# A change to a kernel

A Trainium2 kernel in raw Bass. Each change is traced through the code before it is run; then its result is given, and at the end why.

## The inputs

From the reference program:

~~~python
D_MODEL = 1024
BATCH = 1
SEQ = 1024
DEPTH = 1
N_META = 16
HGRN_HEAD_V = 128
HGRN_WIDTH = D_MODEL // 2
HGRN_HEADS = HGRN_WIDTH // HGRN_HEAD_V
HGRN_EXPAND = 128
HGRN_KDIM = HGRN_HEADS * HGRN_EXPAND
CHUNK = 64
POOL_WINDOWS = (2, 4, 8, 16)
POOL_GROUPS = len(POOL_WINDOWS)
POOL_WIDTH = D_MODEL // 2
POOL_GROUP_DIM = POOL_WIDTH // POOL_GROUPS
D_FF = 2816
CONV_WIDTH = 3
EPS = 1e-6
LOG_FLOOR = 1e-30
SPLITS = (HGRN_KDIM, HGRN_KDIM, HGRN_WIDTH, HGRN_WIDTH, POOL_WIDTH, D_MODEL, D_MODEL)
IN_COLS = sum(SPLITS)
ATT_HEADS = 8
ATT_KV_HEADS = 2
ATT_HEAD_DIM = 64
ATT_GROUP = ATT_HEADS // ATT_KV_HEADS
WINDOW = 128
BLOCK = 128
ML_HEADS = 4
ML_HEAD_DIM = 128
ML_CHUNK = 64
CONV_WIDTH_2 = 4
MEM_LEN = 256
X_HEADS = 4
X_HEAD_DIM = 128
N_GROUPS = 4
EXPERTS_PER_GROUP = 8
N_EXPERTS = N_GROUPS * EXPERTS_PER_GROUP
TOP_K = 2
D_EXPERT = 512
MOE_BLOCK = 128
ATT_Q = ATT_HEADS * ATT_HEAD_DIM
ATT_KV = ATT_KV_HEADS * ATT_HEAD_DIM
ML_W = ML_HEADS * ML_HEAD_DIM
def setup_inputs(seed=0):
    out = dict(first_inputs(seed))
    for name, value in second_inputs(seed + 1).items():
        if name != "x":
            out[name + "_2"] = value
    return out
def setup_inputs(seed=0):
    import zlib
    import numpy as np
    out = dict(_drawn_inputs(seed))
    spreads = {}
    factors = {'ffn_conv_b': 3.187,
     'conv_b_2': 7.349,
     'att_sinks_2': 3.051,
     'norm_att_out_2': 5.505,
     'norm_ml_out_2': 5.01,
     'norm_cross_2': 8.0,
     'norm_mem_2': 8.0,
     'norm_ffn_2': 4.099,
     'b_router_group_2': 5.819,
     'b_router_expert_2': 6.589,
     'norm_final_2': 2.815}
    for name, (base, spread) in spreads.items():
        noise = np.random.default_rng([zlib.crc32(name.encode()), seed]).standard_normal(out[name].shape)
        drawn = base * np.exp(spread * noise) if base else spread * noise
        out[name] = __import__('jax').numpy.asarray(drawn.astype(out[name].dtype))
    for name, factor in factors.items():
        out[name] = (out[name] * factor).astype(out[name].dtype)
    return out
~~~

## The kernel

This version passes the check below. Parts that the changes do not touch are left out, as marked.

~~~python
from contextlib import ExitStack
import concourse.bass as bass
from concourse import mybir
F32 = mybir.dt.float32
F32R = mybir.dt.float32r
I32 = mybir.dt.int32
U32 = mybir.dt.uint32
ALU = mybir.AluOpType
ACT = mybir.ActivationFunctionType
AX = mybir.AxisListType
ds = bass.ds
P = 128
D = 1024
KD = D // P
SEQ = 1024
# ... lines 16 to 21 left out
LIVE = SEQ + TAPS - 1
# ... lines 23 to 28 left out
ROWS = SEQ + META
# ... lines 30 to 34 left out
LN_EXP = "natural_log_exp_and_others"
# ... lines 36 to 38 left out
NB = SEQ // P
ML_H = 4
# ... lines 41 to 45 left out
MAXB = 2 * SEQ // P + NE
PAIRS = 63
ROUTER = NG + NE
def sems(ctx, nc, stage, names):
    return [nc.alloc_semaphore(name=f"{stage}_{n}") for n in names.split()]
# ... lines 51 to 54 left out
def buffer(ctx, nc, name, shape, dt=F32, side="left"):
    return ctx.enter_context(nc.sbuf_tensor(name, shape, dt, side=side))
# ... lines 57 to 64 left out
    for name, _, n in VECS:
# ... lines 66 to 71 left out
VEC = vec_columns()
def stage_constants(nc, ctx, A, K, bank):
    rows_in, rows_zero, made, turned, kept = sems(ctx, nc, "c", "rows_in rows_zero made turned kept")
    ident, ones, vec, level, causal, sums_d = (K[n] for n in ("ident", "ones", "vec", "level", "causal", "reset"))
# ... lines 76 to 78 left out
        block = inner.enter_context(nc.Block())
        @block.sync
        def _(sp):
            sp.wait_ge(rows_zero, 1)
            for name, source, n in VECS:
                a = A[source]
                c = VEC[name]
                if name == "norm_att":
                    for e in range(2):
                        sp.dma_start(rows[c % P:c % P + n, c // P, e * DH:(e + 1) * DH],
                                     a[:, e * n * DH:(e + 1) * n * DH].rearrange("o (j d) -> (o j) d", d=DH)).then_inc(rows_in, 16)
                    continue
                v = a.rearrange("o (k p) -> (o k) p", p=P) if len(a.shape) == 2 else a.rearrange("o t (k p) -> (o t k) p", p=P)
                sp.dma_start(rows[c % P:c % P + n, c // P, :], v).then_inc(rows_in, 16)
            sp.wait_ge(rows_in, 16 * len(VECS) + 16)
# ... lines 94 to 128 left out
        def _(pe):
            pe.wait_ge(rows_in, 16 * len(VECS) + 16)
            pe.wait_ge(made, 6)
            for j in range(2):
                pe.transpose(bank[0][:, j * P:(j + 1) * P], rows[:, j, :], ident[:, :]).then_inc(turned, 1)
        @block.vector
        def _(dve):
            dve.memset(K["eps"][:, :], EPS)
            dve.wait_ge(turned, 2)
            dve.tensor_copy(vec[:, :], bank[0][:, 0:2 * P]).then_inc(kept, 1)
def product(pe, out, w, x, c, n, made=None):
    (wh, wl), (xh, xl) = w, x
    tiles = wh.shape[1]
# ... lines 142 to 153 left out
        self.raw = buffer(inner, nc, name + "_w", [P, 2, tiles, P])
# ... lines 155 to 181 left out
def inverse_root(act, sums, out, eps, log_made, made, n=1, at=0, width=D):
    for j, (s, o) in enumerate(zip(sums, out)):
        act.activation(o, s, ACT.Ln, bias=eps, scale=1.0 / width).then_inc(log_made, 1)
    for j, o in enumerate(out):
        act.wait_ge(log_made, at + j + 1)
        act.activation(o, o, ACT.Exp, scale=-0.5).then_inc(made, 1)
def stage_load(nc, ctx, A, K, bank, h0, u, h0_dram):
    (meta_in, x_in0, x_in1, low_turned, high_turned, meta_turned, low_kept, high_kept, sq_made, sq_used, logs, rstd_made, zeroed,
     stored, u_made, u_hi, u_lo) = sems(
# ... lines 191 to 193 left out
    ident, ones, vec, eps = K["ident"], K["ones"], K["vec"], K["eps"]
# ... lines 195 to 198 left out
        sq = buffer(inner, nc, "l_sq", [P, 2, ROWS])
        rstd = buffer(inner, nc, "l_rstd", [P, ROWS])
        y = buffer(inner, nc, "l_normed", [P, 3, ROWS])
        block = inner.enter_context(nc.Block())
        @block.sync
        def _(sp):
            sp.dma_start(mt[:, :], A["meta_tokens"]).then_inc(meta_in, 16)
            with sp.Fori(0, NB // 2) as i:
                for s in range(2):
                    sp.wait_ge(high_turned, free(2 * i + s))
                    sp.dma_start(xs[:, s, :], x[0, ds((2 * i + s) * P, P), :]).then_inc(x_in[s], 16)
            sp.wait_ge(low_kept, ready(NB - 1))
            sp.wait_ge(high_kept, ready(NB - 1))
            sp.wait_ge(zeroed, 1)
            sp.dma_start(h0_dram, h0[:, :, :]).then_inc(stored, 16)
            sp.wait_ge(stored, 16)
# ... lines 215 to 258 left out
        def _(act):
            act.sem_inc(high_kept, 2)
            with act.Fori(0, NB // 2) as i:
                for s in range(2):
                    act.wait_ge(high_turned, ready(2 * i + s))
                    act.copy(h0[:, 4:8, ds((2 * i + s) * P + META, P)],
                             bank[2 * s + 1][:, :].rearrange("p (k t) -> p k t", t=P)).then_inc(high_kept, 1)
            act.wait_ge(low_kept, ready(NB - 1))
            act.wait_ge(high_kept, ready(NB - 1))
            act.wait_ge(zeroed, 1)
            squares(act, h0, ROWS, sq, sq_made, sq_used)
            act.wait_ge(sq_used, ready(KD - 1))
            inverse_root(act, [bank[5 + j][:, 0:n] for j, (c, n) in enumerate(REAL)],
                         [rstd[:, c:c + n] for c, n in REAL], eps[:, 0:1], logs, rstd_made)
            for k in range(KD):
                act.wait_ge(u_made, k + 1)
                act.copy(u[0][:, k, :], y[:, k % 3, :]).then_inc(u_hi, 1)
# ... lines 276 to 286 left out
        raw = buffer(inner, nc, "p_w", [P, 2, KD, P])
# ... lines 288 to 299 left out
        block = inner.enter_context(nc.Block())
# ... lines 301 to 468 left out
    ident, level, reset = K["ident"], K["level"], K["reset"]
# ... lines 470 to 487 left out
        raw = buffer(inner, nc, "g_w", [P, 2, KD, P])
# ... lines 489 to 493 left out
        block = inner.enter_context(nc.Block())
# ... lines 495 to 778 left out
def stage_branches(nc, ctx, A, K, bank, o, sig_d, pool_d, op, pz, z, zh, pooled):
# ... lines 780 to 784 left out
    ones, vec, eps = K["ones"], K["vec"], K["eps"]
# ... lines 786 to 793 left out
    with ExitStack() as inner:
        proj = buffer(inner, nc, "pool_proj", [P, HALF, P])
        raw = buffer(inner, nc, "b_w", [P, 2, HALF, P])
# ... lines 797 to 799 left out
        sq = buffer(inner, nc, "b_sq", [P, 2, 342])
        rstd = buffer(inner, nc, "b_rstd", [P, 2, 342])
        block = inner.enter_context(nc.Block())
        @block.sync
        def _(sp):
# ... lines 805 to 809 left out
            def gates(n):
# ... lines 811 to 909 left out
        def _(dve):
# ... lines 911 to 930 left out
            for g in range(HALF):
                dve.wait_ge(p_hi, g + 1)
                scale = vec[:, VEC["pool_scale"] + g:VEC["pool_scale"] + g + 1]
# ... lines 934 to 973 left out
def stage_project(nc, ctx, A, K, bank, name, weights, tiles_in, x, y, acc, splits, h, h_load, raw, w_in):
    mm, kept, squared, added, h_in0, h_in1 = sems(ctx, nc, name, "mm kept squared added h_in0 h_in1")
# ... lines 976 to 979 left out
    with ExitStack() as inner:
        wt = Weights(ctx, inner, nc, name, tiles_in, mm)
        sq = buffer(inner, nc, name + "_sq", [P, 2, cols])
        block = inner.enter_context(nc.Block())
        @block.sync
        def _(sp):
            for n in range(KD):
                s = n % 2
                wt.load(sp, n, s, w[:, :, n * P:(n + 1) * P])
                if n >= 2:
                    sp.wait_ge(h_in[s], 16 * (n // 2))
                sp.dma_start(h[:, n, :], h_load[:, n, :]).then_inc(h_in[s], 16)
            for e in range(2):
                sp.dma_start(raw[:, e, :, :], ffn_source(A, e)[:, :, 0:P]).then_inc(w_in[e], 16)
            for s in range(2):
                sp.wait_ge(h_in[s], 8 * KD)
# ... lines 996 to 1015 left out
        def _(dve):
            dve.sem_inc(kept, 2)
            with dve.Fori(0, KD // 2) as i:
                for s in range(2):
                    dve.wait_ge(mm, ready(2 * i + s))
                    for j, (c, n) in enumerate(splits):
                        m = dve.tensor_copy(y[:, ds(2 * i + s, 1), c:c + n], bank[ns * s + j][:, 0:n])
                    m.then_inc(kept, 1)
        @block.scalar
        def _(act):
            act.sem_inc(squared, 2)
            def square(n, s):
                act.wait_ge(kept, ready(n))
                act.wait_ge(added, free(n))
                act.activation(sq[:, s, :], y[:, ds(n, 1), 0:cols], ACT.Square).then_inc(squared, 1)
            wt.high(act, 0, 0, 0)
            wt.high(act, 1, 1, 0)
            with act.Fori(0, KD // 2 - 1) as i:
                for s in range(2):
                    wt.high(act, 2 * i + s + 2, s, i + 1)
                    square(2 * i + s, s)
            square(KD - 2, 0)
            square(KD - 1, 1)
            act.preload_act_table_set(LN_EXP)
        @block.gpsimd
        def _(pool):
            pool.sem_inc(added, 2)
            pool.sem_inc(wt.lo_made, 2)
            wt.low(pool, 0, 0)
            wt.low(pool, 1, 1)
            for n in range(KD):
                if n + 2 < KD:
                    wt.low(pool, n + 2, n % 2)
                if n == KD - 1:
                    continue
                pool.wait_ge(squared, ready(n))
                if n == 0:
                    pool.tensor_copy(acc[:, :], sq[:, 0, :]).then_inc(added, 1)
                else:
                    pool.wait_ge(added, ready(n - 1))
                    pool.tensor_tensor(acc[:, :], acc[:, :], sq[:, n % 2, :], ALU.add).then_inc(added, 1)
def stage_ffn(nc, ctx, A, K, bank, y, acc, h, h_store, u, inner_, raw, w_in):
    (hi_g, hi_u, lo_g, lo_u, first_lo, gmm, umm, g_kept, conv1, conv2, conv3, gelu_made, weighed, inner_made, logs, rstd_made, scaled,
     h_made, sq_made, sq_used, u_hi, u_lo, logs2, rstd2, stored) = sems(
# ... lines 1060 to 1062 left out
    vec, ones, eps = K["vec"], K["ones"], K["eps"]
    sources = [ffn_source(A, e) for e in range(2)]
    cw, cb = VEC["conv_w"], VEC["conv_b"]
    gain = [vec[:, VEC["mix_post"] + k:VEC["mix_post"] + k + 1] for k in range(KD)]
    after = [vec[:, VEC["ffn_pre"] + k:VEC["ffn_pre"] + k + 1] for k in range(KD)]
    uh, ul = u
    with ExitStack() as inner:
# ... lines 1070 to 1072 left out
        sq = buffer(inner, nc, "f_sq", [P, 2, LIVE])
        block = inner.enter_context(nc.Block())
        rstd, token = g, acc
        @block.sync
        def _(sp):
            def load(n):
                for e in range(2):
                    sp.wait_ge(lo_made[e], n + 1)
                    sp.dma_start(raw[:, e, :, :], sources[e][:, :, ds(n * P, P)]).then_inc(w_in[e], 16)
            load(1)
            for k in range(0, KD, 2):
                sp.wait_ge(h_made, k + 2)
                sp.dma_start(h_store[:, k:k + 2, :], h[:, k:k + 2, :]).then_inc(stored, 16)
            with sp.Fori(2, KF) as n:
                load(n)
        @block.gpsimd
        def _(pool):
            pool.wait_ge(first_lo, 2)
            pool.sem_inc(lo_g, 2)
            pool.sem_inc(lo_u, 2)
            with pool.Fori(1, KF) as n:
                for e in range(2):
                    pool.wait_ge(hi_made[e], n + 1)
                    pool.tensor_tensor(wl[:, e, :, :], raw[:, e, :, :], wh[:, e, :, :], ALU.subtract).then_inc(lo_made[e], 1)
        @block.tensor
        def _(pe):
# ... lines 1099 to 1109 left out
            def first(e, splits, at, shift, k, done):
# ... lines 1111 to 1167 left out
        def _(dve):
# ... lines 1169 to 1172 left out
            def scale(k):
# ... lines 1174 to 1223 left out
def stage_down(nc, ctx, A, K, bank, hidden, y, acc, h, h_load):
    w0, w1, hi_made, lo_made, used, mm, kept, squared, added, h_in = sems(
# ... lines 1226 to 1230 left out
        raw = buffer(inner, nc, "d_raw", [P, 2, D])
# ... lines 1232 to 1236 left out
        block = inner.enter_context(nc.Block())
        @block.sync
        def _(sp):
            for half in range(2):
                with sp.Fori(0, PAIRS_K) as i:
                    for s in range(2):
                        sp.wait_ge(lo_made, free(KF * half + 2 * i + s))
                        sp.dma_start(raw[:, s, :], w[ds((2 * i + s) * P, P), :]).then_inc(w_in[s], 16)
                if half == 0:
                    sp.dma_start(h[:, :, :], h_load).then_inc(h_in, 16)
            sp.wait_ge(h_in, 16)
# ... lines 1248 to 1329 left out
        def _(pool):
            for half in range(2):
                part = acc[:, half * BANK:(half + 1) * BANK]
                for j in range(KD):
                    n = KD * half + j
                    if n == 2 * KD - 1:
                        continue
                    pool.wait_ge(squared, n + 1)
                    if j == 0:
                        pool.tensor_copy(part, sqs[:, n % 4, :]).then_inc(added, 1)
                    else:
                        pool.wait_ge(added, n)
                        pool.tensor_tensor(part, part, sqs[:, n % 4, :], ALU.add).then_inc(added, 1)
# ... lines 1343 to 1347 left out
def stage_in2(nc, ctx, A, K, bank, y, h, h_store, u, qa, ka, va, qk, vm, og, cols, dist, sinks, rows_d):
    (gin0, gin1, w0, w1, misc, g_hi, g_lo, g_used, gmm, sig_made, g_kept, hi_made, lo_made, mm, taken, conv, conv_used, cleared,
     gates_made, rturned, act_rows, rows, aturned, cols_made, rows_out, made, logs, rstd_made, scaled, h_made, sq_made, sq_used, u_hi, u_lo, logs2,
     rstd2, turned2, rcol_made, stored) = sems(
# ... lines 1352 to 1355 left out
    ident, vec, reset, ones, eps = K["ident"], K["vec"], K["reset"], K["ones"], K["eps"]
    gain = [vec[:, VEC["ffn_post"] + k:VEC["ffn_post"] + k + 1] for k in range(KD)]
# ... lines 1358 to 1364 left out
    with ExitStack() as inner:
        raw = buffer(inner, nc, "i_raw", [P, KD * WIDTHS2[0]])
# ... lines 1367 to 1369 left out
        gb = buffer(inner, nc, "i_gate_bias", [P, 2 * ML_H])
        gt = buffer(inner, nc, "i_gates", [P, NB, 2 * ML_H])
        rcol = buffer(inner, nc, "i_rstd_cols", [P, NB])
        block = inner.enter_context(nc.Block())
# ... lines 1374 to 1378 left out
        rstd, token = va[:, 1:, :].rearrange("p c t -> p (c t)"), ka[:, P:P + SEQ]
        sq = [og[:, 2 * j:2 * j + 2, :].rearrange("p c t -> p (c t)") for j in range(2)]
# ... lines 1381 to 1424 left out
        def _(pool):
            pool.iota(dist[:, 1, :], [[-1, 2 * WIN]], base=WIN, channel_multiplier=1, allow_small_or_imprecise_dtypes=True).then_inc(made, 1)
            pool.wait_ge(made, 1)
            d = dist[:, 1, :]
            pool.affine_select(d, d, [[-1, 2 * WIN]], ALU.is_ge, -NEG, base=WIN, channel_multiplier=1).then_inc(made, 1)
            pool.wait_ge(made, 2)
            pool.affine_select(d, d, [[1, 2 * WIN]], ALU.is_gt, -NEG, base=0, channel_multiplier=-1).then_inc(made, 1)
            pool.wait_ge(made, 3)
            pool.affine_select(dist[:, 0, :], d, [[1, 2 * WIN]], ALU.is_ge, -NEG, base=-WIN, channel_multiplier=0)
        @block.tensor
        def _(pe):
            def wide(n, first=0):
# ... lines 1437 to 1506 left out
        def _(act):
# ... lines 1508 to 1524 left out
            def keep_group(n, c):
                act.wait_ge(gmm, NB * n + c + 1)
                out, first = wide_bank(NB * n + c), 256 if n == 0 else 0
# ... lines 1528 to 1570 left out
        def _(dve):
# ... lines 1572 to 1584 left out
            def scale(k):
# ... lines 1586 to 1689 left out
def stage_mixers(nc, ctx, A, K, bank, qa, ka, va, qk, vm, og, cols, dist, sinks, rows_d, mk, mv, mem_rows, w_in):
# ... lines 1691 to 1701 left out
    ident, ones, vec, eps, causal = (K[n] for n in ("ident", "ones", "vec", "eps", "causal"))
    KEYS = 2 * WIN
    SC = P ** -0.5
    S, T = bank[0:2], bank[2:4]
# ... lines 1706 to 1708 left out
    with ExitStack() as inner:
# ... lines 1710 to 1731 left out
        block = inner.enter_context(nc.Block())
# ... lines 1733 to 1736 left out
        def wide(h):
            return slice(h * VW, h * VW + P + 1)
# ... lines 1739 to 1747 left out
        def _(sp):
            for c in range(NB):
                if c == 2:
                    sp.dma_start(mem_rows[:, :, :], A["mem_2"][0].rearrange("(b p) d -> p b d", p=P)).then_inc(mem_in, 16)
                    sp.dma_start(wk[:, :, :], w_kv[:, :, 0:BANK]).then_inc(wk_in, 16)
                if c == 4:
                    sp.wait_ge(kv_mm, 2)
                    sp.dma_start(wk[:, :, 0:MEM], w_kv[:, :, BANK:BANK + MEM]).then_inc(wv0, 16)
                if c == 6:
                    sp.wait_ge(kv_mm, 4)
                    sp.dma_start(wk[:, :, MEM:BANK], w_kv[:, :, BANK + MEM:2 * BANK]).then_inc(wv1, 16)
                    for n in range(2):
                        load_out2(sp, A, mem_rows[:, n, :], w_in[n], n + 4)
                if c >= 2:
                    sp.wait_ge(state, c)
                sp.dma_start(bc[:, c % 2, :, :], rows_d[c:c + 1, :, :, :].rearrange("a r h t -> a r (h t)").to_broadcast([P, 2, BANK])).then_inc(bc_in[c % 2], 16)
        @block.gpsimd
        def _(pool):
            ones_column = vm[:, :].rearrange("p (c h t) -> p c h t", c=NB, h=ML_H)[:, :, :, P:P + 1]
            pool.memset(ones_column, 1.0).then_inc(v_ones, 1)
            pool.memset(vz[:, :, :, :], 0.0).then_inc(v_wide, 1)
            pool.wait_ge(v_wide, 1)
            for kv in range(2):
                half = slice(kv * DH, (kv + 1) * DH)
                pool.tensor_copy(vz[:, :, kv, half], va[:, :, half]).then_inc(v_wide, 1)
# ... lines 1773 to 1920 left out
        def _(dve):
# ... lines 1922 to 2009 left out
            def scale(n):
# ... lines 2011 to 2151 left out
    to = raw.rearrange("p (k n) -> p k n", k=KD)
# ... lines 2153 to 2156 left out
def stage_out2(nc, ctx, A, K, bank, qa, h, h_load, uh, ul, acc, raw, wh, wl, w_in):
    (w_hi, w_lo, mm, made, u_hi, squared, added, x_hi, x_lo, x_used, first_lo, ha_low, ha_high, hb_low, hb_high) = sems(
        ctx, nc, "wo2", "w_hi w_lo mm made u_hi squared added x_hi x_lo x_used first_lo ha_low ha_high hb_low hb_high")
# ... lines 2160 to 2162 left out
    after = [vec[:, VEC["norm_cross"] + k:VEC["norm_cross"] + k + 1] for k in range(KD)]
# ... lines 2164 to 2172 left out
    with ExitStack() as inner:
        xh, xl = (buffer(inner, nc, "wo2" + n, [P, KD, BANK], F32R) for n in ("_x_hi", "_x_lo"))
        sq = buffer(inner, nc, "wo2_sq", [P, 2, BANK])
        block = inner.enter_context(nc.Block())
# ... lines 2177 to 2282 left out
        def _(pool):
            def low(n):
                pool.wait_ge(w_hi, n + 1)
                pool.tensor_tensor(wl[:, n % 2, :], raw[:, n % 2, :], wh[:, n % 2, :], ALU.subtract).then_inc(w_lo, 1)
            pool.wait_ge(first_lo, 2)
            pool.sem_inc(w_lo, 2)
            for n in range(TILES):
                if n + 2 <= TILES:
                    low(n + 2)
                e, k = divmod(n, KD)
                half = acc[:, e * BANK:(e + 1) * BANK]
                pool.wait_ge(squared, n + 1)
                if k == 0:
                    pool.tensor_copy(half, sq[:, n % 2, :]).then_inc(added, 1)
                else:
                    pool.wait_ge(added, n)
                    pool.tensor_tensor(half, half, sq[:, n % 2, :], ALU.add).then_inc(added, 1)
def stage_cross(nc, ctx, A, K, bank, h, uh, ul, acc, mk, mv, raw, first_hi, first_lo, w_in):
# ... lines 2301 to 2304 left out
    ident, ones, eps = K["ident"], K["ones"], K["eps"]
# ... lines 2306 to 2309 left out
    with ExitStack() as inner:
        later = [buffer(inner, nc, n, [P, 2, D], F32R) for n in ("x_w_hi2", "x_w_lo2")]
# ... lines 2312 to 2319 left out
        block = inner.enter_context(nc.Block())
# ... lines 2321 to 2327 left out
        def _(sp):
            for n in range(2, 8):
                if n >= 3:
                    sp.wait_ge(lo_made, n - 2)
                if n < 4:
                    sp.dma_start(queries(raw[:, n % 2, :]), wq[:, :, n * P:(n + 1) * P]).then_inc(w_in[n % 2], 16)
                else:
                    c = (n - 4) * 2 * P
                    sp.dma_start(outputs(raw[:, n % 2, :]), wo[:, :, c:c + 2 * P]).then_inc(w_in[n % 2], 16)
        @block.gpsimd
        def _(pool):
            for n in range(1, 8):
                pool.wait_ge(hi_made, n)
                pool.tensor_tensor(wl[n % 4], raw[:, n % 2, :], wh[n % 4], ALU.subtract).then_inc(lo_made, 1)
# ... lines 2342 to 2479 left out
        def _(act):
# ... lines 2481 to 2488 left out
            def exponentials(n):
# ... lines 2490 to 2493 left out
                for j in range(XH):
                    act.activation(pr[:, s, j, :], bank[2 * s + j // 2][:, (j % 2) * MEM:(j % 2 + 1) * MEM], ACT.Exp, scale=rstd[:, 2, n:n + 1],
                                   bias=mx[:, s, j:j + 1], accum_out=den[:, s, 0, j:j + 1]).then_inc(exped, 1)
# ... lines 2497 to 2504 left out
            act.activation(rstd[:, 0, :], bank[3][:, 0:NB], ACT.Ln, bias=eps[:, 0:1], scale=1.0 / D).then_inc(logs, 1)
            act.wait_ge(logs, 1)
            act.activation(rstd[:, 1, :], rstd[:, 0, :], ACT.Exp, scale=-0.5).then_inc(rstd_made, 1)
# ... lines 2508 to 2522 left out
RAW, SPLIT = 6, 4
# ... lines 2524 to 2530 left out
def rows_of(h, b):
    return h[:, :, b * P:(b + 1) * P]
def stage_route(nc, ctx, A, K, bank, h, gates, assigned, token, table, xn_d, list_d, raw, pieces_in):
    (w_in, staged, turned, x_kept, lmm, squared, rstd_made, xn_made, stored_a, stored_b, gw, rmm, cnt, iotas, zeroed, zero_stored, scattered, rows, act_rows, slots_made,
     list_in, list_float, list_turned) = sems(
        ctx, nc, "r", "w_in staged turned x_kept lmm squared rstd_made xn_made stored_a stored_b gw rmm cnt iotas zeroed zero_stored scattered rows act_rows slots_made "
        "list_in list_float list_turned")
    ident, ones, vec, eps, lower = (K[n] for n in ("ident", "ones", "vec", "eps", "lower"))
    stored = (stored_a, stored_b)
    BIG = 64.0
    gn = VEC["norm_ffn2"]
    with ExitStack() as inner:
# ... lines 2543 to 2545 left out
        gain = buffer(inner, nc, "r_gain", [P, D])
        sq = buffer(inner, nc, "r_sq", [P, D])
        xn = buffer(inner, nc, "r_xn", [P, 2, D])
        ss = buffer(inner, nc, "r_ss", [P, 3, NB])
# ... lines 2550 to 2556 left out
        before = buffer(inner, nc, "r_before", [P, NB, NE])
# ... lines 2558 to 2572 left out
        block = inner.enter_context(nc.Block())
        @block.sync
        def _(sp):
            sp.dma_start(wr[:, :, 0:NG], A["w_router_group_2"][0].rearrange("(k p) n -> p k n", p=P)).then_inc(w_in, 16)
            sp.dma_start(wr[:, :, NG:ROUTER], A["w_router_expert_2"][0].rearrange("(k p) n -> p k n", p=P)).then_inc(w_in, 16)
            sp.dma_start(br[:, 0:NG], A["b_router_group_2"].to_broadcast([P, NG])).then_inc(w_in, 16)
            sp.dma_start(br[:, NG:ROUTER], A["b_router_expert_2"].to_broadcast([P, NE])).then_inc(w_in, 16)
            sp.dma_start(gain[:, :], A["norm_ffn_2"].to_broadcast([P, D])).then_inc(w_in, 16)
            for n in range(RAW):
                sp.dma_start(raw[:, n, :], expert_piece(A, n // 4, n % 4)).then_inc(pieces_in[n], 16)
            sp.wait_ge(zeroed, 1)
            sp.dma_start(list_d.rearrange("(b p) o -> b (p o)", p=P), empty[:, :]).then_inc(zero_stored, 16)
            with sp.Fori(0, NB // 2) as i:
                for s in range(2):
                    n = 2 * i + s
                    sp.wait_ge(xn_made, n + 1)
                    sp.dma_start(xn_d[ds(n * P, P), :], xn[:, s, :]).then_inc(stored[s], 16)
            sp.wait_ge(stored[0], 8 * NB)
            sp.wait_ge(stored[1], 8 * NB)
# ... lines 2592 to 2594 left out
        def _(pool):
            pool.iota(empty[:, :], [[1, P]], base=2 * SEQ, channel_multiplier=0).then_inc(zeroed, 1)
            pool.iota(iota[:, :], [[1, NE]], base=0, channel_multiplier=0, allow_small_or_imprecise_dtypes=True).then_inc(iotas, 1)
            pool.iota(stepf[:, :], [[1, MAXB]], base=0, channel_multiplier=0, allow_small_or_imprecise_dtypes=True).then_inc(iotas, 1)
            pool.iota(own[:, :], [[P, 2 * NB]], base=0, channel_multiplier=1).then_inc(iotas, 1)
            with pool.Fori(0, NB // 2) as i:
                for s in range(2):
                    pool.wait_ge(lmm, free(2 * i + s))
                    pool.tensor_copy(hs[:, s, :, :], h[:, :, ds((2 * i + s) * P, P)]).then_inc(staged, 1)
            pool.wait_ge(slots_made, 1)
            pool.wait_ge(zero_stored, 16)
            pool.wait_ge(iotas, 3)
            for j in range(2):
                for b in range(NB):
                    pool.indirect_dma_start(out=list_d, out_offset=bass.IndirectOffsetOnAxis(ap=slots[:, j * NB + b:j * NB + b + 1], axis=0),
                                            in_=own[:, j * NB + b:j * NB + b + 1], in_offset=None).then_inc(scattered, 16)
            pool.wait_ge(scattered, 32 * NB)
        @block.tensor
        def _(pe):
            pe.sem_inc(lmm, 2)
# ... lines 2615 to 2631 left out
            pe.transpose(bank[7][:, 0:MAXB], listf[:, :], ident[0:MAXB, 0:MAXB]).then_inc(list_turned, 1)
        @block.scalar
        def _(act):
            act.preload_act_table_set(LN_EXP)
            act.sem_inc(x_kept, 2)
            with act.Fori(0, NB // 2) as i:
                for s in range(2):
# ... lines 2639 to 2644 left out
                    act.wait_ge(squared, n + 1)
                    act.activation(sq[:, :].rearrange("p (k t) -> p k t", t=P), h[:, :, ds(n * P, P)], ACT.Square,
                                   accum_out=ss[:, 0, ds(n, 1)]).then_inc(squared, 1)
            act.wait_ge(squared, NB + 1)
            act.activation(ss[:, 1, :], ss[:, 0, :], ACT.Ln, bias=eps[:, 0:1], scale=1.0 / D).then_inc(squared, 1)
            act.wait_ge(squared, NB + 2)
            act.activation(ss[:, 2, :], ss[:, 1, :], ACT.Exp, scale=-0.5).then_inc(rstd_made, 1)
            act.wait_ge(act_rows, 1)
            act.activation(g4b[:, :, :], g4b[:, :, :], ACT.Exp).then_inc(act_rows, 1)
            act.wait_ge(act_rows, 3)
            act.activation(sm[:, 6, :], sm[:, 6, :], ACT.Exp).then_inc(act_rows, 1)
        @block.vector
        def _(dve):
# ... lines 2658 to 2667 left out
            dve.sem_inc(squared, 1)
# ... lines 2669 to 2726 left out
            for j, oh in enumerate((oh1, oh2)):
# ... lines 2728 to 2730 left out
            for b in range(NB):
                if b >= 2:
                    dve.wait_ge(stored[b % 2], 16 * (b // 2))
                dve.scalar_tensor_tensor(xn[:, b % 2, :].rearrange("p (k j q) -> p j q k", k=KD, j=KD), rows_of(h, b).rearrange("p j (q k) -> p j q k", k=KD),
                                         ss[:, 2, b:b + 1], gain[:, :].rearrange("p (j q k) -> p j q k", j=KD, k=KD), ALU.mult, ALU.mult).then_inc(xn_made, 1)
            extra = MAXB - NE
            then(dve.tensor_copy(tf[:, 0:NE], iota[0:1, :]))
            then(dve.tensor_tensor(big[0:1, 0:extra, :], stepf[0:1, 0:extra].unsqueeze(2).to_broadcast([1, extra, NE]), ex[0:1, 2, :].unsqueeze(1).to_broadcast([1, extra, NE]), ALU.is_ge))
# ... lines 2739 to 2744 left out
            dve.tensor_copy(table[:, :], tf[:, :])
            then(dve.memset(assigned[:, MAXB:MAXB + 2], 0))
            dve.wait_ge(list_in, 16)
            dve.tensor_copy(listf[:, :], lists[:, :]).then_inc(list_float, 1)
# ... lines 2749 to 2761 stand in the diff
        from_ = buffer(inner, nc, "k_from", [P, 2], I32)
        to = buffer(inner, nc, "k_to", [P, 2], I32)
        xg = buffer(inner, nc, "k_rows", [P, 2, D])
        xh = buffer(inner, nc, "k_x_hi", [P, KD, P], F32R)
        xl = buffer(inner, nc, "k_x_lo", [P, KD, P], F32R)
        sg = buffer(inner, nc, "k_silu", [P, BANK])
        hb = buffer(inner, nc, "k_h", [P, BANK])
# ... lines 2769 to 2777 stand in the diff
        def _(sp):
            loops = sp.value_load(table[0:1, PAIRS:PAIRS + 1], min_val=NE // 2 - 1, max_val=MAXB // 2 - 1)
            def load(turn, r, e, j):
                sp.wait_ge(lo_made, RAW * turn + r - RAW + 1)
# ... lines 2782 to 2787 stand in the diff
                last = expert(ds(2 * i + 1, 1))
                for s in range(2):
# ... lines 2790 to 2793 left out
                        load(b + ahead, r, e if j < 4 else last, j)
                    last = e
# ... lines 2796 to 2801 stand in the diff
            loops = pool.value_load(table[0:1, PAIRS:PAIRS + 1], min_val=NE // 2 - 1, max_val=MAXB // 2 - 1)
            def index(g, to_, s, from__, b):
                pool.tensor_copy(to_[:, s:s + 1], from__[:, ds(b, 1)]).then_inc(index_made, 1)
                pool.wait_ge(index_made, g)
            def gather(g, b, s):
                index(g, from_, s, token, b)
                pool.sem_inc(waited, 1)
                pool.wait_ge(waited, 1)
                pool.indirect_dma_start(out=xg[:, s, :], out_offset=None, in_=xn_d,
                                        in_offset=bass.IndirectOffsetOnAxis(ap=from_[:, s:s + 1], axis=0)).then_inc(gathered[s], 16)
            def scatter(g, b, s):
                index(g, to, s, assigned, b)
                pool.wait_ge(y_kept_a, b + 1)
                pool.wait_ge(y_kept_b, b + 1)
                pool.sem_inc(waited, 1)
                pool.wait_ge(waited, 1)
                pool.indirect_dma_start(out=y_d, out_offset=bass.IndirectOffsetOnAxis(ap=to[:, s:s + 1], axis=0),
                                        in_=y[:, s, :], in_offset=None).then_inc(stored[s], 16)
            def end(n, s):
                pool.wait_ge(stored[s], n)
                pool.sem_inc(y_stored, 1)
# ... lines 2823 to 2828 left out
            with pool.Fori(0, loops) as i:
                for s in range(2):
                    b = 2 * i + 2 + s
                    scatter(4 * i + 2 * s + 5, b - 2, s)
                    pool.wait_ge(turned, b + 1)
                    gather(4 * i + 2 * s + 6, b + 2, s)
# ... lines 2835 to 2841 stand in the diff
            pool.wait_ge(ended, 2)
        @block.tensor
        def _(pe):
            loops = pe.value_load(table[0:1, PAIRS:PAIRS + 1], min_val=NE // 2 - 1, max_val=MAXB // 2 - 1)
            def rows(n_in, s):
                pe.wait_ge(gathered[s], 16 * n_in)
                for k in range(KD):
                    m = pe.transpose(bank[k // 4][:, (k % 4) * P:(k % 4 + 1) * P], xg[:, s, k * P:(k + 1) * P], ident[:, :])
                m.then_inc(turned, 1)
            def three(out, hi, lo, q, c, first, last):
                col = slice(c, c + BANK)
                pe.matmul(out, hi, wh[:, q, col], start=first, stop=False)
                pe.matmul(out, hi, wl[:, q, col], start=False, stop=False)
                return pe.matmul(out, lo, wh[:, q, col], start=False, stop=last)
            def widen(turn, r, q, j):
                pe.wait_ge(lo_made, RAW * turn + r + 1)
# ... lines 2858 to 2862 left out
            def narrow(turn, r, q, half):
                pe.wait_ge(lo_made, RAW * turn + r + 1)
                for k in range(2):
                    x = 2 * half + k
                    for c in range(2):
                        m = three(bank[5 + c][:, :], hh[:, x, :], hl[:, x, :], q, k * D + c * BANK, x == 0, x == KE - 1)
# ... lines 2869 to 2918 left out
        def _(act):
            loops = act.value_load(table[0:1, PAIRS:PAIRS + 1], min_val=NE // 2 - 1, max_val=MAXB // 2 - 1)
            def high(turn, r, q, fresh=False):
                n = RAW * turn + r
                act.wait_ge(pieces_in[r], 16 * turn + 16)
# ... lines 2924 to 2926 left out
            def rows_high(b):
                act.wait_ge(turned, b + 1)
                for h in range(2):
                    act.copy(xh[:, KE * h:KE * h + KE, :], tiles(bank[h][:, :])).then_inc(x_hi, 1)
            def hidden_high(b):
                act.wait_ge(hturned, b + 1)
                act.copy(hh[:, :, :], tiles(bank[4][:, :])).then_inc(h_hi, 1)
# ... lines 2934 to 2962 left out
                for s in range(2):
                    body(2 * i + 2 + s, s, (2, 0)[s], True)
# ... lines 2965 to 2970 stand in the diff
            def low(turn, r, q):
                dve.wait_ge(hi_made, RAW * turn + r + 1)
                dve.tensor_tensor(wl[:, q, :], raw[:, r, :], wh[:, q, :], ALU.subtract).then_inc(lo_made, 1)
            def rows_low(b):
                for h in range(2):
                    dve.wait_ge(x_hi, 2 * b + h + 1)
                    half = slice(KE * h, KE * h + KE)
                    dve.tensor_tensor(xl[:, half, :], tiles(bank[h][:, :]), xh[:, half, :], ALU.subtract).then_inc(x_lo, 1)
            def hidden_low(b):
                dve.wait_ge(h_hi, b + 1)
                dve.tensor_tensor(hl[:, :, :], tiles(bank[4][:, :]), hh[:, :, :], ALU.subtract).then_inc(h_lo, 1)
# ... lines 2982 to 2986 left out
            def keep(b, s, n_done):
                dve.wait_ge(used, n_done)
                dve.wait_ge(y_stored, b + 1)
                dve.tensor_copy(y[:, s, BANK:D], bank[6][:, :]).then_inc(y_kept_b, 1)
# ... lines 2991 to 3012 left out
                for s in range(2):
                    body(2 * i + 2 + s, s, (2, 0)[s], True)
# ... lines 3015 to 3074 stand in the diff
def program(nc, A, out):
    h0_d = nc.dram_tensor("h0_scratch", [P, KD, ROWS], F32).ap()
    q_d, k_d, lf_d = (nc.dram_tensor(n, [CHUNKS, P, HALF, P], F32).ap() for n in ("q_scratch", "k_scratch", "lf_scratch"))
# ... lines 3078 to 3081 left out
    h2_d = nc.dram_tensor("h2_scratch", [P, KD, SEQ], F32).ap()
    xn_d = nc.dram_tensor("xn_scratch", [SEQ, D], F32).ap()
    list_d = nc.dram_tensor("slot_assignments", [MAXB * P, 1], I32).ap()
    rows_d = nc.dram_tensor("gate_rows", [NB, 2, ML_H, P], F32).ap()
    y_d = nc.dram_tensor("y_scratch", [2 * SEQ + P, D], F32).ap()
    with ExitStack() as ctx:
        K = constants(ctx, nc)
        bank = [ctx.enter_context(nc.psum_tensor(f"bank{j}", [P, BANK], F32)) for j in range(8)]
        before = nc.snapshot_sems()
        stage_constants(nc, ctx, A, K, bank)
        with ExitStack() as gated:
            o = buffer(gated, nc, "o", [P, HALF, LIVE])
            with ExitStack() as inputs:
                u_pair = tuple(buffer(inputs, nc, n, [P, KD, ROWS], F32R, side="right") for n in ("u_hi", "u_lo"))
                with ExitStack() as tokens:
# ... lines 3097 to 3109 left out
        with ExitStack() as ffn:
            hidden = buffer(ffn, nc, "hidden", [P, KF, SEQ])
            with ExitStack() as squared:
# ... lines 3113 to 3116 left out
                w_in = sems(ctx, nc, "f", "wg_in wu_in")
# ... lines 3118 to 3123 left out
            gates = buffer(ctx, nc, "gates", [P, 2 * NB], side="right")
            assigned = buffer(ctx, nc, "assigned", [P, MAXB + 2], I32, side="right")
            token = buffer(ctx, nc, "token", [P, MAXB + 2], I32, side="right")
            table = buffer(ctx, nc, "table", [1, 64], I32, side="right")
# ... lines 3128 to 3133 left out
            stage_down(nc, ctx, A, K, bank, hidden, y, ka[:, P:P + SEQ], h, h1_d[:, :, TAPS - 1:])
        end_part(nc, before)
        memory = ExitStack()
        with mixers:
# ... lines 3138 to 3142 left out
            with ExitStack() as pair:
                u_pair = [tiles_of(buffer(pair, nc, n, [P, KD, SEQ], F32R)) for n in ("u_mix_hi", "u_mix_lo")]
# ... lines 3145 to 3147 left out
            raw = buffer(memory, nc, "x_w", [P, 2, D])
            w_in = sems(ctx, nc, "x", "w_in0 w_in1")
            stage_mixers(nc, ctx, A, K, bank, qa, ka, va, h, vm, og, cols, dist, sinks, rows_d, mk, mv, raw, w_in)
        with memory:
            uh, ul = (buffer(memory, nc, n, [P, 2, KD, BANK], F32R) for n in ("u_cross_hi", "u_cross_lo"))
            acc = buffer(memory, nc, "stream_squares", [P, SEQ])
            wh, wl = (buffer(memory, nc, n, [P, 2, D], F32R) for n in ("x_w_hi", "x_w_lo"))
            with att:
                stage_out2(nc, ctx, A, K, bank, qa, h, h2_d, uh, ul, acc, raw, wh, wl, w_in)
            stage_cross(nc, ctx, A, K, bank, h, uh, ul, acc, mk, mv, raw, wh, wl, w_in)
        end_part(nc, before)
        with ExitStack() as experts:
# ... lines 3160 to 3167 stand in the diff
        "att_sinks_2", "norm_att_out_2", "norm_ml_out_2", "w_out_2", "norm_cross_2", "norm_mem_2", "w_cq_2", "w_ckv_2",
        "w_co_2", "norm_ffn_2", "w_router_group_2", "b_router_group_2", "w_router_expert_2", "b_router_expert_2",
        "w_e_gate_2", "w_e_up_2", "w_e_down_2", "norm_final_2"]
def kernel(**inputs):
# ... lines 3172 to 3181 left out
    out = nc.dram_tensor("out_0_dram", (1, SEQ, D), F32, kind="ExternalOutput").ap()
# ... lines 3183 to 3185 left out
~~~

## The check

Each version is built for the chip and then run in the instruction-level simulator with its race detector on. The run must end, and the outputs must be finite and agree with the reference within bounds. A version can fail by a data race, a semaphore race, a deadlock, NaN or inf, wrong values, a read of memory that it has not written, or a refusal by the build. The simulator fills memory that was never written with NaN and refuses most reads of bytes that still belong to an earlier tile.

## Change 1, to the kernel above

~~~diff
--- before.py
+++ after.py
@@ -2749,13 +2749,15 @@
             dve.wait_ge(list_turned, 1)
             then(dve.tensor_copy(assigned[:, 0:MAXB], bank[7][:, 0:MAXB]))
             then(dve.tensor_scalar(token[:, :], assigned[:, :], SEQ - 1, None, ALU.bitwise_and))
-def stage_experts(nc, ctx, A, K, bank, assigned, token, table, xn_d, y_d, raw, pieces_in):
+def stage_experts(nc, ctx, A, K, bank, assigned, token, table, xn_d, y_d, raw, pieces_in, h, gates, out):
     (g0, g1, turned, x_hi, x_lo, used, hi_made, lo_made, silu_made, hb_made, hturned, h_hi, h_lo,
      y_kept_a, y_kept_b, s0, s1, index_made, waited, ended, y_stored) = sems(
         ctx, nc, "k", "g0 g1 turned x_hi x_lo used hi_made lo_made silu_made hb_made hturned h_hi h_lo "
         "y_kept_a y_kept_b s0 s1 index_made waited ended y_stored")
     gathered, stored = (g0, g1), (s0, s1)
-    ident = K["ident"]
+    all_stored, gain_in, first, mixed, squared, normed, out_stored = sems(ctx, nc, "o2", "all_stored gain_in first mixed squared normed out_stored")
+    loaded = sems(ctx, nc, "o2", " ".join(f"in{r}" for r in range(RAW)))
+    ident, eps = K["ident"], K["eps"]
     with ExitStack() as inner:
         wh = buffer(inner, nc, "k_w_hi", [P, SPLIT, PIECE], F32R)
         wl = buffer(inner, nc, "k_w_lo", [P, SPLIT, PIECE], F32R)
@@ -2769,9 +2771,16 @@
         hh = buffer(inner, nc, "k_h_hi", [P, KE, P], F32R)
         hl = buffer(inner, nc, "k_h_lo", [P, KE, P], F32R)
         y = buffer(inner, nc, "k_y", [P, 2, D])
+        sq = buffer(inner, nc, "y_sq", [P, D])
+        gain = buffer(inner, nc, "y_gain", [P, D])
+        ss = buffer(inner, nc, "y_ss", [P, 3, NB])
         block = inner.enter_context(nc.Block())
         def tiles(ap):
             return ap.rearrange("p (k t) -> p k t", t=P)
+        def wide(ap):
+            return ap.rearrange("p (k t) -> p k t", t=P)
+        def made(j, b):
+            return wide(raw[:, b % RAW, j * D:(j + 1) * D])
         def turn_of(j):
             return (-1, j + 4) if j < 2 else (0, j - 2)
         @block.sync
@@ -2782,6 +2791,7 @@
                 sp.dma_start(raw[:, r, :], expert_piece(A, e, j)).then_inc(pieces_in[r], 16)
             def expert(b):
                 return sp.value_load(table[0:1, b], min_val=0, max_val=NE - 1)
+            sp.dma_start(gain[:, :], A["norm_final_2"].rearrange("(a d) -> a d", a=1).to_broadcast([P, D])).then_inc(gain_in, 16)
             for n in range(RAW, 10):
                 load(n // RAW, n % RAW, (1, 0)[n >= 8], n - 4)
             with sp.Fori(0, loops) as i:
@@ -2796,6 +2806,16 @@
             last = expert(ds(2 * loops + 1, 1))
             for j in range(2):
                 load(2 * loops + 1, 4 + j, last, 4 + j)
+            sp.wait_ge(all_stored, 2)
+            for b in range(NB):
+                if b >= RAW:
+                    sp.wait_ge(mixed, b - RAW + 1)
+                for j in range(2):
+                    sp.dma_start(raw[:, b % RAW, j * D:(j + 1) * D], y_d[j * SEQ + b * P:j * SEQ + (b + 1) * P, :]).then_inc(loaded[b % RAW], 16)
+            for b in range(NB):
+                sp.wait_ge(normed, b + 1)
+                sp.dma_start(out[0, b * P:(b + 1) * P, :].rearrange("p (k t) -> p k t", t=P), rows_of(h, b)).then_inc(out_stored, 16)
+            sp.wait_ge(out_stored, 16 * NB)
         @block.gpsimd
         def _(pool):
             pool.sem_inc(y_stored, 2)
@@ -2835,7 +2855,9 @@
                     end(16 * i + 16, s)
             for s in range(2):
                 scatter(4 * loops + 5 + s, 2 * loops + s, s)
+            for s in range(2):
                 end(16 * loops + 16, s)
+                pool.sem_inc(all_stored, 1)
             for s in range(2):
                 pool.wait_ge(gathered[s], 16 * loops + 32)
                 pool.sem_inc(ended, 1)
@@ -2965,6 +2987,16 @@
             hidden_high(2 * loops + 1)
             keep(2 * loops, 0, 12 * loops + 10)
             keep(2 * loops + 1, 1, 12 * loops + 12)
+            act.preload_act_table_set(LN_EXP)
+            for b in range(NB):
+                act.wait_ge(mixed, b + 1)
+                if b:
+                    act.wait_ge(squared, 3 * b)
+                act.activation(wide(sq[:, :]), rows_of(h, b), ACT.Square, accum_out=ss[:, 0, b:b + 1]).then_inc(squared, 1)
+                act.wait_ge(squared, 3 * b + 1)
+                act.activation(ss[:, 1, b:b + 1], ss[:, 0, b:b + 1], ACT.Ln, bias=eps[:, 0:1], scale=1.0 / D).then_inc(squared, 1)
+                act.wait_ge(squared, 3 * b + 2)
+                act.activation(ss[:, 2, b:b + 1], ss[:, 1, b:b + 1], ACT.Exp, scale=-0.5).then_inc(squared, 1)
         @block.vector
         def _(dve):
             loops = dve.value_load(table[0:1, PAIRS:PAIRS + 1], min_val=NE // 2 - 1, max_val=MAXB // 2 - 1)
@@ -3015,60 +3047,19 @@
             hidden_low(2 * loops + 1)
             keep(2 * loops, 0, 12 * loops + 10)
             keep(2 * loops + 1, 1, 12 * loops + 12)
-def stage_finish(nc, ctx, A, K, bank, h, gates, y_d, out):
-    a0, a1, b0, b1, gain_in, first, mixed, squared, normed, stored = sems(ctx, nc, "o2", "a0 a1 b0 b1 gain_in first mixed squared normed stored")
-    ga, gb = (a0, a1), (b0, b1)
-    eps = K["eps"]
-    with ExitStack() as inner:
-        ya = buffer(inner, nc, "ya", [P, 2, D])
-        yb = buffer(inner, nc, "yb", [P, 2, D])
-        sq = buffer(inner, nc, "y_sq", [P, D])
-        gain = buffer(inner, nc, "y_gain", [P, D])
-        ss = buffer(inner, nc, "y_ss", [P, 3, NB])
-        block = inner.enter_context(nc.Block())
-        def tiles(ap):
-            return ap.rearrange("p (k t) -> p k t", t=P)
-        @block.sync
-        def _(sp):
-            sp.dma_start(gain[:, :], A["norm_final_2"].rearrange("(a d) -> a d", a=1).to_broadcast([P, D])).then_inc(gain_in, 16)
-            for b in range(NB + 2):
-                if b < NB:
-                    if b >= 2:
-                        sp.wait_ge(mixed, b - 1)
-                    for j, (buf, sem) in enumerate(((ya, ga), (yb, gb))):
-                        sp.dma_start(buf[:, b % 2, :], y_d[j * SEQ + b * P:j * SEQ + (b + 1) * P, :]).then_inc(sem[b % 2], 16)
-                if b >= 2:
-                    sp.wait_ge(normed, b - 1)
-                    sp.dma_start(out[0, (b - 2) * P:(b - 1) * P, :].rearrange("p (k t) -> p k t", t=P), rows_of(h, b - 2)).then_inc(stored, 16)
-            sp.wait_ge(stored, 16 * NB)
-        @block.vector
-        def _(dve):
             def norm(b):
                 dve.wait_ge(squared, 3 * b + 3)
                 if b == 0:
                     dve.wait_ge(gain_in, 16)
-                dve.scalar_tensor_tensor(rows_of(h, b), rows_of(h, b), ss[:, 2, b:b + 1], tiles(gain[:, :]), ALU.mult, ALU.mult).then_inc(normed, 1)
+                dve.scalar_tensor_tensor(rows_of(h, b), rows_of(h, b), ss[:, 2, b:b + 1], wide(gain[:, :]), ALU.mult, ALU.mult).then_inc(normed, 1)
             for b in range(NB):
-                dve.wait_ge(ga[b % 2], 16 * (b // 2 + 1))
-                dve.scalar_tensor_tensor(rows_of(h, b), tiles(ya[:, b % 2, :]), gates[:, b:b + 1], rows_of(h, b), ALU.mult, ALU.add).then_inc(first, 1)
-                dve.wait_ge(gb[b % 2], 16 * (b // 2 + 1))
+                dve.wait_ge(loaded[b % RAW], 32 * (b // RAW + 1))
+                dve.scalar_tensor_tensor(rows_of(h, b), made(0, b), gates[:, b:b + 1], rows_of(h, b), ALU.mult, ALU.add).then_inc(first, 1)
                 dve.wait_ge(first, b + 1)
-                dve.scalar_tensor_tensor(rows_of(h, b), tiles(yb[:, b % 2, :]), gates[:, NB + b:NB + b + 1], rows_of(h, b), ALU.mult, ALU.add).then_inc(mixed, 1)
+                dve.scalar_tensor_tensor(rows_of(h, b), made(1, b), gates[:, NB + b:NB + b + 1], rows_of(h, b), ALU.mult, ALU.add).then_inc(mixed, 1)
                 if b:
                     norm(b - 1)
             norm(NB - 1)
-        @block.scalar
-        def _(act):
-            act.preload_act_table_set(LN_EXP)
-            for b in range(NB):
-                act.wait_ge(mixed, b + 1)
-                if b:
-                    act.wait_ge(squared, 3 * b)
-                act.activation(tiles(sq[:, :]), rows_of(h, b), ACT.Square, accum_out=ss[:, 0, b:b + 1]).then_inc(squared, 1)
-                act.wait_ge(squared, 3 * b + 1)
-                act.activation(ss[:, 1, b:b + 1], ss[:, 0, b:b + 1], ACT.Ln, bias=eps[:, 0:1], scale=1.0 / D).then_inc(squared, 1)
-                act.wait_ge(squared, 3 * b + 2)
-                act.activation(ss[:, 2, b:b + 1], ss[:, 1, b:b + 1], ACT.Exp, scale=-0.5).then_inc(squared, 1)
 def end_part(nc, before):
     nc.clear_and_free_semaphores(nc.allocated_since(before))
     nc.all_engine_barrier()
@@ -3160,8 +3151,7 @@
             raw = buffer(experts, nc, "k_raw", [P, RAW, PIECE], side="right")
             pieces_in = sems(ctx, nc, "k", " ".join(f"piece_in{r}" for r in range(RAW)))
             stage_route(nc, ctx, A, K, bank, h, gates, assigned, token, table, xn_d, list_d, raw, pieces_in)
-            stage_experts(nc, ctx, A, K, bank, assigned, token, table, xn_d, y_d, raw, pieces_in)
-        stage_finish(nc, ctx, A, K, bank, h, gates, y_d, out)
+            stage_experts(nc, ctx, A, K, bank, assigned, token, table, xn_d, y_d, raw, pieces_in, h, gates, out)
 _INS = ["x", "meta_tokens", "mix_norm_pre", "mix_norm_post", "w_in", "hgrn_lower_bounds", "hgrn_out_norm", "w_branch_hgrn",
         "pool_proj", "pool_scale", "w_branch_pool", "w_out", "ffn_norm_pre", "ffn_norm_post", "ffn_w_gate", "ffn_w_up",
         "ffn_conv_w", "ffn_conv_b", "ffn_w_down", "mem_2", "norm_mix_2", "w_in_2", "b_gates_2", "conv_w_2", "conv_b_2",
~~~

### Trace

1. Hunks in order.
- Signature of `stage_experts` gains `h, gates, out`. New semaphores: `all_stored gain_in first mixed squared normed out_stored` and six `loaded`. `eps` comes from `K`.
- New buffers `sq`, `gain` ([P, D]) and `ss` ([P, 3, NB]). New helpers `wide` and `made`.
- SP: `gain` load at the start. At the end it waits `all_stored`, loads `y_d` rows into `raw`, then stores `out`.
- Pool: the last two scatters are issued before both `end` calls, and each `end` is followed by an `all_stored` increment.
- ScalarE: table preload and the Square/Ln/Exp chain appended.
- VectorE: mixing and norm appended, reading `raw` through `made`.
- `stage_finish`, with `ya`, `yb` and its block boundary, is removed. The caller passes the new arguments.

2. Removed boundary. The old `stage_finish` began after the experts block ended, so every expert access was finished. Now the only gate for the `y_d` reads and the `raw` overwrites is `sp.wait_ge(all_stored, 2)`. Four things must lie behind it: all scatters landed, all weight DMAs into `raw` landed, all ScalarE reads of `raw` and all VectorE reads of `raw`.

3. Scatters landed? In the loop, trip i issues one scatter per s, and `end(16 * i + 16, s)` waits for it. Trip 0 gives 16. Trip 7, if it exists, gives 128. After `loops` trips the tail scatter brings `stored[s]` to `16 * loops + 16`, which is what the tail `end` waits for. Each slot has one scatter in flight at a time, so the full count means that the data landed. The Trainium skill says a DMA's semaphore shows landed data only at the full count, and the wait is for the full count. Both slots increment `all_stored` after their waits, so 2 means both.

4. Tail order on Pool: does issuing scatter 1 before `end` 0 break an index count or overwrite an index? The counts are `4 * loops + 5 + s`. The last loop trip uses up to `4*(loops-1) + 2 + 6 = 4*loops + 4`, so the tail continues at 5 and 6. The two scatters use columns `to[:, 0:1]` and `to[:, 1:2]`, and the earlier scatter from each column was awaited by the loop's `end`. Could delaying `end` 0 starve VectorE or ScalarE? `keep(2 * loops + 1, ...)` needs `y_stored` at `2*loops + 2`. The initial `sem_inc(y_stored, 2)` plus 2 per trip already supplies that, so no cycle forms.

5. Is a weight piece still being read in `raw` when SP overwrites it? The last loads are `load(2 * loops + 1, 4 + j, last, 4 + j)`, slots 4 and 5 of turn `2*loops+1`, so 6 * (2*loops + 2) = 12*loops + 12 pieces exist. The last `keep` waits `used` at `12 * loops + 12`, the same count. The PE's `narrow` waits `lo_made >= RAW * turn + r + 1`; for r = 5 on the last turn that is 12*loops + 12, so every `low` read of `raw` is complete. `low` itself waits `hi_made` for the same piece, which covers the ScalarE reads. `high` waits `pieces_in[r]`, which covers the weight DMAs. `scatter` waits `y_kept_a` and `y_kept_b` at b + 1, so the last scatter follows all of this. The PE call sites are left out, but the printed waits and equal counts agree.

6. `raw` slots for the rows. `PIECE` is 2*D, since `narrow` indexes `k * D + c * BANK` with k up to 1. `made(1, b)` ends at 2*D, in range. For b = 0..5 there are fresh slots and `loaded[b]` reaches 32 after two DMAs. b = 6 reuses slot 0 after `mixed >= 1`, and b = 7 slot 1 after `mixed >= 2`. They bring `loaded` to 64, matching `32 * (b // RAW + 1)`. Both VectorE reads are complete at that point: the second carries `mixed`, and it started only after `first >= b + 1`. Two DMAs share the semaphore, but the wait is for their sum, so no partial count can pass.

7. VectorE order. b = 0: `first` 1, `mixed` 1. b = 1: mix, then `norm(0)` waits `squared >= 3`. b = 7: mix, `norm(6)` waits 21, then `norm(7)` waits 24. ScalarE makes 3 increments per block after `mixed >= b + 1`, so the final total is 24. `norm(b)` overwrites `rows_of(h, b)` only after Square has read it. The next mix touches another column range.

8. ScalarE. The Ln and Exp waits chain on `squared`, and `sq` is rewritten only after `squared >= 3 * b`. The preload follows both last `keep` calls, after the expert loop's activations. The set contains exp and ln. Square under this preload was already used in `stage_finish` and `stage_route`.

9. SP deadlock? SP issues all eight loads before any store, needing at most `mixed >= 2`. VectorE reaches that from blocks 0 and 1, whose only waits are on `loaded`, `first`, ScalarE and `gain_in`, and never on a store. The stores then wait `normed` 1..8, and `out_stored` reaches 128 = 16 * NB.

10. Names. `h` is now a parameter, while `rows_high` and `rows_low` use `for h in range(2)`. Those loops are inside their own nested functions, so the outer `h` is untouched in the printed lines. `three` has parameters `out` and `first`, also local. `stored` remains `(s0, s1)`, and the output uses `out_stored`. Some engine body lines are left out and cannot be checked for rebinding.

11. First writes. `gain` is loaded under `gain_in`, awaited before `norm(0)`. `ss` columns are written before use. `gates` and `h` were finished by `stage_route`, whose block precedes this one, and no printed expert line touches either. `y_d` is read over rows 0..2*SEQ-1, the same rows as before.

12. Space. The experts part gains 4096 + 4096 + 96 = 8288 bytes per partition. The printed large buffers are wh and wl 64 KiB, `raw` 48, `h` 32, `xg` 8, `xh`/`xl` 8, `y` 8, and the 2 KiB tiles about 8: 176 KiB. With 8.1 more it is about 184 against roughly 208 usable. The constants' full sizes are left out, but several KiB remain for them. Operands are SBUF only, on VectorE and ScalarE, in the old forms.

13. Weighing. No fault is met in the printed lines. The riskiest new access is the DMA of `y_d` rows into `raw` inside the expert block. It is closed by `sp.wait_ge(all_stored, 2)`, behind the last `keep` at `used >= 12 * loops + 12`. What remains open is the unseen constants' space and the unprinted bodies. The forecast is a pass.

Verdict before the run: it passes the check (chance of passing: 88 in 100).

### Result

The version failed with a data race.

~~~text
RaceCondition: Single-core race (core 0)
WRITE(y_scratch) without proper synchronization with prior op WRITE(y_scratch) that updates k_s0 to 256, but this WRITE only waited on k_s0 >= 240 since its last clear or decrement (91 increments before that are not counted). Both are SDMA packets (numbered per (queue, engine) ring, over the whole run, in the order their producers registered them): prior is packet #80 on SWDGE queue 0 (qPoolDynamic) engine 8; current is packet #81 on SWDGE queue 0 (qPoolDynamic) engine 8: same ring (engine 8), but no packet from #80 up to (not including) #81 carries DMB or WB, and a bit on the later packet its [cut]
Prior Instruction I-15102 :  PL DMACopy out=[dt.float32@y_scratch_set:[[1024, 2176], [1, 1024]]] in=[dt.float32@k_y_set:[[2048, 128], [1, 1024]], dt.int32@k_to_set:[[2, 128], [1, 1]], R[Pool_last_index_15100]] queue=qPoolDynamic mode=Copy oob_is_err=True cce_op=AluOpType.bypass single_packet=False ant_dge_precooked=False  update:S[k_s0]+=16
Current Instruction I-15119 :  PL DMACopy out=[dt.float32@y_scratch_set:[[1024, 2176], [1, 1024]]] in=[dt.float32@k_y_set+1024:[[2048, 128], [1, 1024]], dt.int32@k_to_set+1:[[2, 128], [1, 1]], R[Pool_last_index_15117]] queue=qPoolDynamic mode=Copy oob_is_err=True cce_op=AluOpType.bypass single_packet=False ant_dge_precooked=False  update:S[k_s1]+=16
~~~

## Trying a fix

The message names two Pool scatters that write `y_scratch`: the prior one, I-15102, brings `k_s0` to 256; the current one, I-15119, updates `k_s1` and had only `k_s0 >= 240` behind it. With `loops` = 15, 240 is the last loop trip's `end(16 * i + 16, s)`, and 256 is the tail's `16 * loops + 16`. The added second `for s in range(2):` put both tail scatters before either `end`, so scatter 1 starts while scatter 0 may still be writing. Both cover all of `y_d` as declared, and one ring does not order a write after a write. The message is cut after its ring clause. Step 4 checked only counts and indices. A repair can put the wait on `stored[0]` at 256 before scatter 1; removing the added loop header does that. The printed loop already has this order.

~~~diff
--- before.py
+++ after.py
@@ -2856,5 +2856,4 @@
             for s in range(2):
                 scatter(4 * loops + 5 + s, 2 * loops + s, s)
-            for s in range(2):
                 end(16 * loops + 16, s)
                 pool.sem_inc(all_stored, 1)
~~~

Pool now waits for `stored[0]` at its full count before it issues scatter 1, as in the version that passed. `all_stored` still reaches 2 only after both waits, so SP's gate is unchanged. No count or buffer changes, and neither `keep` depends on the moved wait. The remaining risk is a second fault that the race hid in the merged finish: the overwrites of `raw`, the shared `loaded` counts or a rebound name. The printed waits cover these. Chance of passing: 90 in 100.

The patched version passed the check.

The run confirms that the restored wait is enough for this check, and that the race hid no other fault that this check finds; the patched version was not run on a chip. The patch cures the fault with a real wait and gives up the overlap of the two tail scatters. The rest of the merge stays. "Step 4 checked only counts and indices" is too narrow: the step also asked whether delaying `end` 0 could starve VectorE or ScalarE. "The printed waits cover these" says too much: no wait covers a rebound name, and some of the engine body lines are left out, so on that point the forecast rested on lines that are not printed.

## Why change 1 failed

The rule agrees with the Trainium skill's DMA page: sharing a ring does not by itself order the writes of two DMAs, and the ordering that a kernel author has is a wait on the first DMA's completion semaphore. Before the change, the tail's `end` for s = 0 stood between the two scatters and gave that wait.

On a chip (not run) the overlap looks harmless. `own` gives each real row a distinct value, and each is scattered once, so real rows cannot repeat. Only the padding rows from `base=2 * SEQ` can, and the loads stop at row 2 * SEQ - 1. The checker objects because both scatters write `y_scratch` with no wait between them, and the padding rows can be in both.

The trace in hindsight. Step 4 went wrong. It asked whether "issuing scatter 1 before `end` 0" breaks an index count, overwrites an index column or starves an engine, but never asked what the two DMAs write. Step 3 had noted "Each slot has one scatter in flight at a time", which is true per slot and says nothing across slots, since both slots write `y_d`. Its gate was tested only for the later reads and the `raw` overwrites.

The printed code showed it: `scatter` has `out=y_d` with a runtime offset, and the padding rows from `base=2 * SEQ` can be in both scatters. In the main loop each `scatter` is followed by its own `end(16 * i + 16, s)` before the next one, which is the protection that the tail lost and the patched version has again.

Step 13 then named the `y_d` load into `raw` as the riskiest new access and passed over the pair of scatters. Its sentence "No fault is met in the printed lines" was false, since the diff prints both the moved `end` and the two `scatter` calls.

To carry over. When a change moves a DMA's completion wait past another DMA that may write the same bytes, such as a second indirect scatter into one DRAM tensor, check that a wait for the first DMA's full count still precedes the second; padding rows that both may write count too, even if the rows that matter are distinct.
